# A change to a kernel

A Trainium2 kernel in raw Bass. Each change is traced through the code before it is run; then its result is given, and at the end why.

## The inputs

From the reference program:

~~~python
D_MODEL = 1024
BATCH = 1
SEQ = 256
DEPTH = 2
NORM_EPS = 1e-6
D_FF = 2816
FFN_RES_SCALE = 0.5
CONV_K = 4
SSD_HEADS = 16
SSD_HEAD_DIM = 64
SSD_WIDTH = SSD_HEADS * SSD_HEAD_DIM
SSD_GROUPS = 2
SSD_STATE = 128
SSD_CHUNK = 128
SSD_XBC = SSD_WIDTH + 2 * SSD_GROUPS * SSD_STATE
LRU_WIDTH = 1024
LRU_BLOCKS = 16
LRU_BLOCK_DIM = LRU_WIDTH // LRU_BLOCKS
LRU_C = 8.0
HYB_IN = SSD_WIDTH + SSD_XBC + SSD_HEADS + LRU_WIDTH + LRU_WIDTH
HYB_SPLITS = (SSD_WIDTH,
              SSD_WIDTH + SSD_XBC,
              SSD_WIDTH + SSD_XBC + SSD_HEADS,
              SSD_WIDTH + SSD_XBC + SSD_HEADS + LRU_WIDTH)
HYB_OUT = SSD_WIDTH + LRU_WIDTH
DIFF_HEADS = 8
DIFF_HEAD_DIM = 64
DIFF_WIDTH = DIFF_HEADS * 2 * DIFF_HEAD_DIM
Q_BLOCK = 128
ROPE_THETA = 500000.0
ROT_DIM = DIFF_HEAD_DIM // 4
N_EVEN = (DEPTH + 1) // 2
N_ODD = DEPTH // 2
kernel_name = "hybrid_ssd_rglru_diffattn_macaron"
~~~

The reference program's inputs, by name, type and shape:

~~~text
x: float32 [1, 256, 1024]
norm_ff1: float32 [2, 1024]
ffn1_gate: float32 [2, 1024, 2816]
ffn1_up: float32 [2, 1024, 2816]
ffn1_down: float32 [2, 2816, 1024]
norm_mix: float32 [2, 1024]
norm_ff2: float32 [2, 1024]
ffn2_gate: float32 [2, 1024, 2816]
ffn2_up: float32 [2, 1024, 2816]
ffn2_down: float32 [2, 2816, 1024]
hyb_w_in: float32 [1, 1024, 4624]
ssd_conv_w: float32 [1, 4, 1536]
ssd_conv_b: float32 [1, 1536]
ssd_dt_bias: float32 [1, 16]
ssd_a_log: float32 [1, 16]
ssd_d: float32 [1, 16]
ssd_norm: float32 [1, 1024]
lru_conv_w: float32 [1, 4, 1024]
lru_conv_b: float32 [1, 1024]
lru_w_ra: float32 [1, 16, 64, 64]
lru_b_ra: float32 [1, 1024]
lru_w_ix: float32 [1, 16, 64, 64]
lru_b_ix: float32 [1, 1024]
lru_lambda: float32 [1, 1024]
hyb_w_out: float32 [1, 2048, 1024]
dif_w_qkv: float32 [1, 1024, 3072]
dif_lq1: float32 [1, 64]
dif_lk1: float32 [1, 64]
dif_lq2: float32 [1, 64]
dif_lk2: float32 [1, 64]
dif_subln: float32 [1, 128]
dif_w_o: float32 [1, 1024, 1024]
final_norm: float32 [1024]
~~~

## The kernel

This version passes the check below. Parts that the changes do not touch are left out, as marked.

~~~python
import math
from contextlib import ExitStack
import numpy as np
import concourse.bass as bass
from concourse import mybir
P = 128
D, T, FF = 1024, 256, 2816
DT, FT = D // P, FF // P
TC = T // P
F32, F32R, BF16 = mybir.dt.float32, mybir.dt.float32r, mybir.dt.bfloat16
# ... lines 11 to 18 stand in the diff
XBC, LW = 1536, 1024
NX, NL = XBC // P, LW // P
HEADS, HD = 16, 64
AH = 8
COL_Z, COL_XBC, COL_DT = 0, 1024, 2560
COL_GATE, COL_XB = 2576, 3600
LAMBDA_INIT = 0.8 - 0.6 * math.exp(-0.3 * 1)
MASKED = -3.0e38
SQRT_UP = 2.0 ** 40
PHASES = [("ffn", 0), ("hyb", 0), ("ffn", 1), ("ffn", 2), ("att", 0), ("ffn", 3)]
PAIRS = {"ffn": FT + DT, "hyb": 18 + DT, "att": 12 + DT // 2}
# ... lines 30 to 40 left out
NCON = _at
# ... lines 42 to 48 left out
def trunk(nc, a, out, phases=PHASES):
    ctx = ExitStack()
    with ctx:
        def sb(name, shape, dt=F32):
            return ctx.enter_context(nc.sbuf_tensor(name, shape, dt))
        def sem(name):
            return ctx.enter_context(nc.semaphore(name))
        raw = sb("raw", [P, RING, SLOT])
        whi = sb("whi", [P, RING, SLOT], F32R)
        wlo = sb("wlo", [P, RING, SLOT], F32R)
        h = sb("h", [P, DT, T])
        xn = sb("xn", [P, DT, 2, T], F32R)
        hid = sb("hid", [P, FT, 2, T], F32R)
# ... lines 62 to 66 left out
        con = sb("con", [P, NCON])
        eps = sb("eps", [P, 1])
        arena = sb("arena", [P, 16272])
# ... lines 70 to 72 left out
        psum = ctx.enter_context(nc.psum_tensor("psum", [P, 8, 512], F32))
        banks = [psum[:, i, :] for i in range(8)]
        scores_ps = psum[:, 5:7, :]
        def cst(name):
            lo_, hi_ = CON[name]
            return con[:, lo_:hi_]
        ones = cst("ones")
        s_vec = sem("s_vec")
        s_ones = sem("s_ones")
        s_const = sem("s_const")
# ... lines 83 to 89 stand in the diff
        s_whi = sem("s_whi")
        s_wlo = sem("s_wlo")
        s_blk = sem("s_blk")
        s_h = sem("s_h")
        s_hr = sem("s_hr")
        s_xhi = sem("s_xhi")
        s_xlo = sem("s_xlo")
        s_sq = sem("s_sq")
# ... lines 98 to 111 left out
        s_gu = sem("s_gu")
        s_cor = sem("s_cor")
# ... lines 114 to 123 left out
            first.append(first[-1] + PAIRS[kind])
        def hidden_before(n):
            return FT * sum(1 for kind, _ in phases[:n] if kind == "ffn")
        gu = arena[:, 0:1024].rearrange("p (b g t) -> p b g t", b=2, g=2)
        act_g = arena[:, 1024:1536].rearrange("p (b t) -> p b t", b=2)
        hu = arena[:, 1536:2048].rearrange("p (b t) -> p b t", b=2)
        cor = arena[:, 2048:3072].rearrange("p (b g t) -> p b g t", b=2, g=2)
        fin = arena[:, 4096:4096 + DT * T].rearrange("p (d t) -> p d t", d=DT)
# ... lines 132 to 174 stand in the diff
            dve.tensor_tensor(wlo[:, s, 0:k * P], raw[:, s, 0:k * P], whi[:, s, 0:k * P].bitcast(F32),
                              ALU.subtract).then_inc(s_wlo, 1)
        def multiply(pe, b, s, k, x, k0, acc, start=True, stop=True, need=None, part=None):
            hi, lo = tile_of(whi, s, k), tile_of(wlo, s, k)
            pe.wait_ge(s_whi, b + 1)
            for j in part or range(k):
                t = k0 + j
                if need:
                    need(t)
                pe.matmul(acc, hi[:, j, :], x[:, t, 0, :], start=start and j == 0, stop=False)
                pe.matmul(acc, hi[:, j, :], x[:, t, 1, :], start=False, stop=False)
            pe.wait_ge(s_wlo, b + 1)
            for j in part or range(k):
                mm = pe.matmul(acc, lo[:, j, :], x[:, k0 + j, 0, :], start=False, stop=stop and j == k - 1)
            if j == k - 1:
                mm.then_inc(s_blk, 1)
        def multiply_wide(pe, b, s, k, x, k0, acc, start=True, stop=True, need=None, part=None, rounded_done=None,
                          rest=None):
            hi, lo = tile_of(whi, s, k), tile_of(wlo, s, k)
            pe.wait_ge(s_whi, b + 1)
            own = rest is not None
            rest = rest if own else acc[:, T:2 * T]
            for j in part or range(k):
                t = k0 + j
                if need:
                    need(t)
                mm = pe.matmul(acc, hi[:, j, :], x[:, t, :, :], start=start and j == 0,
                               stop=own and stop and j == k - 1)
            if rounded_done is not None:
                mm.then_inc(rounded_done, 1)
            pe.wait_ge(s_wlo, b + 1)
            for j in part or range(k):
                mm = pe.matmul(rest, lo[:, j, :], x[:, k0 + j, 0, :], start=own and start and j == 0,
                               stop=stop and j == k - 1)
            if j == k - 1:
                mm.then_inc(s_blk, 1)
        def early_tiles(n):
            late = 2 if n and phases[n - 1][0] == "att" else 1
            return range(0, DT - late), range(DT - late, DT)
        def wide(g, m):
            return banks[(2 + m, m)[g]]
        def rest_of(g):
            return banks[5 + g][:, 0:T]
# ... lines 218 to 223 stand in the diff
            return banks[pair % 2][:, :].rearrange("p (g t) -> p g t", g=2)
        def convert_hi(act, pair, k):
            for b in (2 * pair, 2 * pair + 1):
                split_hi(act, b, b % RING, k, b // RING)
# ... lines 228 to 236 stand in the diff
        def plain(split):
            split()
        def read_out(eng, pair):
            if pair < 0:
                return
            n = max(m for m in range(len(phases)) if first[m] <= pair)
            kind, j = phases[n][0], pair - first[n]
            inner = {"ffn": FT, "hyb": 18, "att": 12}[kind]
            if j >= inner:
                eng.wait_ge(s_h, DT * n + {"ffn": j - inner + 1, "hyb": j - inner - 1, "att": 2 * (j - inner + 1)}[kind])
            elif kind == "ffn":
                eng.wait_ge(s_gu, hidden_before(n) + j + 1)
            elif kind == "hyb":
                eng.wait_ge(s_pr, j + 1)
            elif j < AH:
# ... lines 252 to 254 left out
        def fresh(eng, n, d):
            if n == 0:
                eng.wait_ge(s_x[max(i for i, (k0, _) in enumerate(PARTS) if k0 <= d)], 16)
            else:
                eng.wait_ge(s_h, DT * (n - 1) + d + 1)
        def residual_hi(act, n, d):
            fresh(act, n, d)
            w = norm_weight(phases, n) + d
            if n == len(phases):
                act.activation(fin[:, d, :], h[:, d, :], ACT.Copy, scale=vec[:, w:w + 1]).then_inc(s_fw, 1)
                return
            act.activation(xn[:, d, 0, :], h[:, d, :], ACT.Copy, scale=vec[:, w:w + 1]).then_inc(s_xhi, 1)
            scalar_square(act, n, d)
        def residual_lo(dve, n, d):
# ... lines 269 to 272 left out
            dve.wait_ge(s_xhi, DT * n + d + 1)
            w = norm_weight(phases, n) + d
            dve.scalar_tensor_tensor(xn[:, d, 1, :], h[:, d, :], vec[:, w:w + 1],
                                     xn[:, d, 0, :].bitcast(F32), ALU.mult, ALU.subtract).then_inc(s_xlo, 1)
            vector_sum(dve, n, d)
        xsq = arena[:, 4096:4096 + DT * T].rearrange("p (d t) -> p d t", d=DT)
        def input_squares(act, d):
            act.activation(xsq[:, d:d + 2, :], h[:, d:d + 2, :], ACT.Square).then_inc(s_xsq, 1)
        def input_sums(dve, step):
            if step < 3:
                dve.wait_ge(s_xsq, step + 2)
                if step:
                    dve.wait_ge(s_xadd, step)
                dve.tensor_tensor(xsq[:, 0:2, :], xsq[:, 0:2, :], xsq[:, 2 * step + 2:2 * step + 4, :],
                                  ALU.add).then_inc(s_xadd, 1)
            else:
                dve.wait_ge(s_xadd, 3)
                dve.tensor_tensor(sumsq[:], xsq[:, 0, :], xsq[:, 1, :], ALU.add).then_inc(s_xadd, 1)
# ... lines 291 to 296 left out
        def residual_square(pool, n, d):
# ... lines 298 to 309 left out
            pool.tensor_tensor(sumsq[:], sumsq[:], sq[:], ALU.add).then_inc(s_acc, 1)
# ... lines 311 to 321 left out
        def vector_sum(dve, n, d):
# ... lines 323 to 326 left out
            dve.tensor_tensor(sumsq[:], sumsq[:], sq_slot(d), ALU.add).then_inc(s_acc, 1)
# ... lines 328 to 330 left out
        def token_sums(pe, n):
            if n:
                pe.wait_ge(s_acc, DT * (squares_before(n) + 1))
                pe.wait_ge(s_rms, n)
                if n == 1:
                    pe.wait_ge(s_const, 32)
            else:
                pe.wait_ge(s_xadd, 4)
                pe.wait_ge(s_ones, 16)
            pe.matmul(sums_bank(n), ones, sumsq[:], start=True, stop=True).then_inc(s_stat, 1)
# ... lines 341 to 345 left out
        def last_sums(pe):
# ... lines 347 to 351 left out
            for c in range(TC):
                mm = pe.matmul(banks[4 + c][:, 0:1], sq[:, c * P:(c + 1) * P], ones[:, 0:1], start=False, stop=True)
            mm.then_inc(s_lsum, 1)
        def last_root(act):
            act.wait_ge(s_lsum, 1)
            act.activation(last_rms, psum[:, 4:4 + TC, 0:1].rearrange("p c t -> p (c t)"), ACT.Sqrt, scale=1.0 / D,
                           bias=eps[:, 0:1]).then_inc(s_lrms, 1)
        def last_spread(pe):
            pe.wait_ge(s_lrb, 1)
            for c in range(TC):
                mm = pe.matmul(banks[6][:, c * P:(c + 1) * P], last_scale[:, c:c + 1].to_broadcast([P, P]), cst("ident"),
                               start=True, stop=True)
            mm.then_inc(s_lbc, 1)
# ... lines 365 to 371 left out
        def reciprocal_of_rows(dve, src, dst, turned, few, semaphore):
            base = turns[0]
            turns[0] += 2
            dve.transpose(turned, src).then_inc(s_turn, 1)
# ... lines 376 to 378 left out
            dve.transpose(blocks_of_32(dst), few.unsqueeze(2).to_broadcast([P, few.shape[1], 32])).then_inc(semaphore, 1)
# ... lines 380 to 382 left out
            reciprocal_of_rows(dve, rms[:], rb[:], rb[:], small[:, 150:158], s_rb)
            dve.wait_ge(s_rb, n + 1)
        def add_residual(dve, n, d, acc, scale):
            dve.wait_ge(s_acc, DT * squares_before(n) + d + 1)
            dve.scalar_tensor_tensor(h[:, d, :], acc, scale, h[:, d, :], ALU.mult, ALU.add).then_inc(s_h, 1)
        def ffn_matrices(i):
            pre = "ffn1" if i % 2 == 0 else "ffn2"
            return [a[f"{pre}_{m}"][i // 2] for m in ("gate", "up", "down")]
# ... lines 391 to 413 stand in the diff
                    load(sp, it * RING + (b0 + 2 * FT + s), s,
# ... lines 415 to 427 stand in the diff
                                  need=need, rounded_done=s_dhi if m else None, rest=rest_of(g))
# ... lines 429 to 467 stand in the diff
            read_out(pe, p1 - 2)
            down(p1, 0, lambda t: pe.wait_ge(s_hlo, hb + t + 1))
            down(p1 + 1, 1)
            with pe.Fori(1, DT // 2) as it:
                for g in range(2):
                    pe.wait_ge(s_h, it * 2 + (DT * n + g - 1))
# ... lines 474 to 482 stand in the diff
            def hidden_hi(q, g, j):
                act.wait_ge(s_hu, q + 1)
                act.activation(hid[:, bass.ds(j, 1), 0, :].rearrange("p a t -> p (a t)"), hu[:, g, :],
                               ACT.Copy).then_inc(s_hhi, 1)
            if n == 0:
                for i, (k0, k1) in enumerate(PARTS):
# ... lines 489 to 521 stand in the diff
                if e < 2:
                    corrections(p0 + FT - 2 + e, e)
                    silu(hb + FT - 2 + e, e)
                    hidden_hi(hb + FT - 2 + e, e, FT - 2 + e)
                else:
                    if n + 1 == len(phases) and e == 2:
                        act.activation(small[:, 4:5], eps[:, 0:1], ACT.Sqrt).then_inc(s_table, 1)
                    residual_hi(act, n + 1, e - 2)
                convert_hi(act, p0 + FT + e, KD)
                if n + 1 < len(phases) and phases[n + 1][0] == "hyb":
                    if e == 3:
                        lambda_exp_of_lru(act)
                    elif e == 4:
                        lambda_ln_of_lru(act)
            def left(d):
                def work(split):
                    residual_hi(act, n + 1, d)
                    split()
                return work
# ... lines 541 to 552 stand in the diff
            def product(q, g):
                dve.wait_ge(s_gn, q + 1)
                dve.wait_ge(s_silu, q + 1)
                dve.tensor_tensor(hu[:, g, :], act_g[:, g, :], gu[:, g, 1, :], ALU.mult).then_inc(s_hu, 1)
            def hidden_lo(q, g, j):
# ... lines 558 to 567 stand in the diff
                hidden_lo(q, g, it * 2 + (g - 2))
            if n == 0:
                for i, (k0, k1) in enumerate(PARTS):
# ... lines 571 to 599 stand in the diff
                if e < 2:
                    q = hb + FT - 2 + e
                    merge(p0 + FT - 2 + e, q, e)
                    normalize(q, e)
                    product(q, e)
                    hidden_lo(q, e, FT - 2 + e)
                else:
                    down_out(dve, n, e - 2)
                convert_lo(dve, p0 + FT + e, KD)
                if n + 1 < len(phases) and phases[n + 1][0] == "hyb":
                    if e == 2:
                        lambda_args(dve)
                    elif e == 4:
                        lambda_u(dve)
                    elif e == 5:
                        lambda_value_of_lru(dve)
            def left(d):
                def work(split):
                    down_out(dve, n, d)
                    split()
                return work
            return [left(DT - 2), left(DT - 1), plain, plain]
        def down_out(dve, n, d):
            p = first[n] + FT + d
            at = hidden_before(n) // FT * DT + d
# ... lines 625 to 627 left out
            acc = wide(0, d % 2)
            dve.scalar_tensor_tensor(h[:, d, :], acc[:, 0:T], 0.5, h[:, d, :], ALU.mult, ALU.add).then_inc(s_hr, 1)
            dve.wait_ge(s_hr, 2 * at + 1)
            dve.scalar_tensor_tensor(h[:, d, :], acc[:, T:2 * T], 0.5, h[:, d, :], ALU.mult, ALU.add).then_inc(s_hr, 1)
            dve.wait_ge(s_blk, 2 * p + 2)
            dve.wait_ge(s_hr, 2 * at + 2)
            dve.scalar_tensor_tensor(h[:, d, :], rest_of(d % 2), 0.5, h[:, d, :], ALU.mult, ALU.add).then_inc(s_h, 1)
# ... lines 635 to 751 left out
        XT_BANK = (4, 2, 7, 7)
# ... lines 753 to 779 left out
        def lambda_u(dve):
            dve.wait_ge(s_lme, 2)
            dve.tensor_scalar(lt[2], lt[1], 1.0, None, ALU.add).then_inc(s_lmu, 1)
# ... lines 783 to 797 left out
        def hyb_weights(pool):
            pool.memset(arena[:, 7168:9216], 0.0).then_inc(s_zero, 1)
# ... lines 800 to 830 left out
        def hyb_tensor(pe, n, i):
            p0 = first[n]
            def dt_product():
                pe.wait_ge(s_wdt, 1)
                for k in range(DT):
                    mm = pe.matmul(banks[3][0:2 * HEADS, :], wdt_parts[:, k, :], xn[:, k, :, :],
                                   start=k == 0, stop=k == DT - 1)
                mm.then_inc(s_dtp, 1)
# ... lines 839 to 842 left out
            def dt_to_tokens():
                pe.wait_ge(s_dtx, 1)
                pe.wait_ge(s_sel, 1)
                for c in range(TC):
                    for g in range(2):
                        mm = pe.matmul(dt_tok[:, c * HEADS:(c + 1) * HEADS], dt_parts[:, g, c * P:(c + 1) * P], part_sum,
                                       start=g == 0, stop=g == 1)
                mm.then_inc(s_dtt, 1)
# ... lines 851 to 857 left out
            def c_dot_b():
                pe.wait_ge(s_xc, 4)
                pe.wait_ge(s_rms, n + 1)
                for g in range(2):
                    bm, cm, out_ = xbc[:, 8 + g, :], xbc[:, 10 + g, :], cb_ps[:, g, :]
                    pe.matmul(out_[:, 0:T], bm[:, 0:P], cm, start=True, stop=True)
                    mm = pe.matmul(out_[:, T:T + P], bm[:, P:T], cm[:, P:T], start=True, stop=True)
                mm.then_inc(s_cbp, 1)
            def x_to_tokens(g):
# ... lines 867 to 872 left out
                for c in range(TC):
                    for m in range(2):
                        mm = pe.transpose(banks[XT_BANK[g]][:, (2 * c + m) * P:(2 * c + m + 1) * P],
                                          xbc[:, 2 * g + m, c * P:(c + 1) * P], ident)
                mm.then_inc(s_xtp, 1)
# ... lines 878 to 905 left out
            def group_sums():
                pe.wait_ge(s_gs, 2 * NL)
                for t in range(NL):
# ... lines 909 to 911 left out
                    mm = pe.matmul(banks[3 + g][:, 0:T], ones, sz[:, t, :], start=t % 4 == 0, stop=t % 4 == 3)
                    if t % 4 == 3:
                        mm.then_inc(s_ysum, 1)
# ... lines 915 to 928 left out
            for j in range(18):
                read_out(pe, p0 + j - 2)
                for m in range(2):
                    b = 2 * (p0 + j) + m
                    for part in early_tiles(n) if j + m == 0 else (None,):
                        multiply(pe, b, b % RING, DT, xn, 0, half(p0 + j, m),
                                 need=(lambda t: pe.wait_ge(s_xlo, DT * n + t + 1)) if j + m == 0 else None, part=part)
# ... lines 936 to 943 left out
            def out_block(k, part=None):
# ... lines 945 to 948 left out
                multiply(pe, b, b % RING, DT, hid, 8 * q, out_sum(d), start=q == 0, stop=q == 1,
                         need=ready if d == 0 else None, part=part)
# ... lines 951 to 960 left out
        def hyb_scalar(act, n, i, before):
# ... lines 962 to 984 left out
            def take_sums():
                act.wait_ge(s_sums, 1)
                act.activation(cs, sum_rows, ACT.Copy).then_inc(s_cs, 1)
                act.activation(tok[:, 2 * HEADS:], sum_tok, ACT.Copy).then_inc(s_tok, 1)
# ... lines 989 to 992 left out
            def take_cb_off():
                act.wait_ge(s_cbp, 1)
                act.activation(cbm[:, :, P:T], cb_ps[:, :, P:T], ACT.Copy).then_inc(s_cbo, 1)
# ... lines 996 to 1049 left out
            def lru_hi(k):
                act.wait_ge(s_yb, k + 1)
                for m in range(2):
                    act.activation(hid[:, 8 + 2 * k + m, 0, :], gate_of(k)[:, m, :], ACT.Copy).then_inc(s_bhi, 1)
# ... lines 1054 to 1060 left out
            def y_hi(t):
                act.wait_ge(s_yn, t + 1)
                act.activation(hid[:, t, 0, :], xbc[:, t, :], ACT.Copy).then_inc(s_yhi, 1)
# ... lines 1064 to 1100 left out
            def left(d):
                def work(split):
                    split()
                    residual_hi(act, n + 1, d)
                return work
# ... lines 1106 to 1114 left out
        def hyb_vector(dve, n, i, before):
            p0 = first[n]
            link = chain(dve, s_sp)
            def scaled(j, dst):
                dve.wait_ge(s_blk, 2 * (p0 + j) + 2)
                dve.tensor_tensor(dst, both(p0 + j), rb2, ALU.mult).then_inc(s_pr, 1)
            def conv_taps(j):
                for k in (2, 1, 0):
                    for m in range(2):
                        o, name, step, c = conv_tile(2 * j + m)
# ... lines 1125 to 1134 left out
            def dt_weights():
                dve.wait_ge(s_hw, 80)
                dve.wait_ge(s_blk, 2 * p0)
                top, rest = (wdt_parts[:, :, HEADS * g:HEADS * g + HEADS] for g in range(2))
# ... lines 1139 to 1172 left out
            def take_cb():
                dve.wait_ge(s_cbp, 1)
                dve.wait_ge(s_cbo, 1)
                blocks = cb_ps[:, :, 0:3 * P].rearrange("p g (c t) -> p g c t", c=3)[:, :, 0:3:2, :]
                dst = cbm.rearrange("p g (c t) -> p g c t", c=3)[:, :, 0:3:2, :]
                dve.tensor_tensor(dst, blocks, tri.unsqueeze(1).unsqueeze(1).to_broadcast([P, 2, 2, P]),
                                  ALU.mult).then_inc(s_cb, 1)
            def take_x(g):
                dve.wait_ge(s_xtp, g + 1)
                src = banks[XT_BANK[g]][:, :].rearrange("p (c q e) -> p c q e", c=TC, q=4)
# ... lines 1183 to 1324 left out
            def left(d):
                def work(split):
                    dve.wait_ge(s_blk, 2 * (p0 + 18) + OUT_BLOCKS.index((d, 1)) + 1)
                    add_residual(dve, n, d, out_sum(d), 1.0)
                    split()
                    residual_lo(dve, n + 1, d)
                return work
            def last(split):
                for d in (DT - 2, DT - 1):
                    dve.wait_ge(s_blk, 2 * (p0 + 18) + OUT_BLOCKS.index((d, 1)) + 1)
# ... lines 1335 to 1391 left out
        on, squares = (places[x].rearrange("p (b k e) -> p b k e", b=2, k=4) for x in ("on", "squares"))
        oss, orms, orb = (small[:, 42 + 8 * k:50 + 8 * k].rearrange("p (b k) -> p b k", b=2) for k in range(3))
        O_BANK, OT_BANK = (2, 5, 6, 2), (4, 4, 3, 5)
        VW = 4 * P
# ... lines 1396 to 1408 left out
        def turn(sp, t):
# ... lines 1410 to 1417 left out
        def att_sync(sp, n, i):
# ... lines 1419 to 1426 left out
            for g in range(2):
                for q in range(4):
                    if q % 2 == 0:
                        turn(sp, 4 + 2 * g + q // 2)
                    sp.wait_ge(s_wlo, b - RING + 1)
                    sp.dma_start(v_tile(raw, b), w[2 * P * q:2 * P * q + 2 * P, 2 * D + VW * g:2 * D + VW * g + VW]
                                 .rearrange("(k p) m -> p k m", p=P)).then_inc(s_raw[b % RING], 16)
# ... lines 1434 to 1437 left out
        def att_tensor(pe, n, i):
# ... lines 1439 to 1442 left out
            def scale_to_tokens():
                pe.wait_ge(s_lame, 1)
                pe.wait_ge(s_rb, n + 1)
                for c in range(TC):
                    mm = pe.matmul(banks[3][:, 2 + c:3 + c], rb[:, c * P:(c + 1) * P], ident[:, 0:1], start=True,
                                   stop=True)
                mm.then_inc(s_rbt, 1)
            def scores(t):
# ... lines 1451 to 1457 left out
                for rows, cols, at_, to in ((0, P, 0, P), (P, T, P, W3)):
                    for c in range(2):
                        q, k = (qr[64 * c:64 * c + 64, t % 2, g, :] for g in range(2))
                        mm = pe.matmul(banks[5 + c][:, at_:to], q[:, rows:rows + P], k[:, 0:cols], start=False,
                                       stop=to == W3)
                mm.then_inc(s_sc, 1)
            def weights_turned(t):
# ... lines 1465 to 1467 left out
                for k in range(3):
                    mm = pe.transpose(banks[7][:, k * P:k * P + P], aa[:, t % 2, k * P:k * P + P], ident)
                mm.then_inc(s_tr, 1)
            def outputs(i):
# ... lines 1472 to 1479 left out
                for m in range(2):
# ... lines 1481 to 1485 left out
                    mm = pe.matmul(o[:, P:T], ats[:, t, T:W3], v1, start=False, stop=True)
                mm.then_inc(s_o, 1)
            def outputs_turned(i):
# ... lines 1489 to 1493 left out
                for k in range(4):
                    mm = pe.transpose(banks[OT_BANK[i]][:, k * P:(k + 1) * P], on[:, i % 2, k, :], ident)
                mm.then_inc(s_ot, 1)
# ... lines 1497 to 1503 left out
            for j in range(AH):
                read_out(pe, p0 + j - 2)
                for m in range(2):
                    b = 2 * (p0 + j) + m
                    for part in early_tiles(n) if j + m == 0 else (None,):
                        multiply(pe, b, b % RING, DT, xn, 0, half(p0 + j, m),
                                 need=(lambda t: pe.wait_ge(s_xlo, DT * n + t + 1)) if j + m == 0 else None, part=part)
# ... lines 1511 to 1514 left out
            def v_block(g, q):
# ... lines 1516 to 1520 left out
                hi, lo = v_tile(whi, b), v_tile(wlo, b)
                pe.wait_ge(s_whi, b + 1)
# ... lines 1523 to 1527 left out
                pe.wait_ge(s_wlo, b + 1)
                for c in range(TC):
                    for k in range(2):
                        mm = pe.matmul(v_bank(n, g, c)[:, 0:VW], xn[:, 2 * q + k, 0, c * P:(c + 1) * P], lo[:, k, :],
                                       start=False, stop=q == 3 and k == 1)
                mm.then_inc(s_blk, 1)
# ... lines 1534 to 1552 left out
            def out_block(k, part=None):
# ... lines 1554 to 1561 left out
                multiply(pe, b, b % RING, DT, hid, 0, out_acc(n, k),
                         need=(lambda t: pe.wait_ge(s_olo, t // 2 + 1)) if k == 0 else None, part=part)
# ... lines 1564 to 1579 left out
        def att_scalar(act, n, i, before):
# ... lines 1581 to 1591 left out
            def take_weights(t):
                act.wait_ge(s_tr, t + 1)
                act.activation(ats[:, t, :], banks[7][:, 0:W3], ACT.Copy).then_inc(s_ats, 1)
            def take_scale():
                act.wait_ge(s_rbt, 1)
                act.activation(rtok, banks[3][:, 2:2 + TC], ACT.Copy).then_inc(s_rtok, 1)
            def take_qk(t):
                act.wait_ge(s_blk, 2 * (p0 + t) + 2)
# ... lines 1600 to 1602 left out
                act.activation(qk[:, t % 2, :, :], both(p0 + t), ACT.Copy).then_inc(s_qraw, 1)
            def take_v(g):
                act.wait_ge(s_blk, 2 * (p0 + AH) + 4 * g + 4)
# ... lines 1606 to 1622 left out
            def output_hi(i):
                act.wait_ge(s_ot, i + 1)
                act.activation(hid[:, 2 * i:2 * i + 2, 0, :], banks[OT_BANK[i]][:, :].rearrange("p (m t) -> p m t", m=2),
                               ACT.Copy, scale=wsub).then_inc(s_ohi, 1)
# ... lines 1627 to 1664 left out
            def left(e):
                def work(split):
                    for m in range(2):
                        residual_hi(act, n + 1, 2 * e + m)
                    split()
                return work
            return [left(2), plain, left(3), plain]
        def att_vector(dve, n, i, before):
# ... lines 1673 to 1680 left out
            def lambda_value():
                dve.wait_ge(s_lame, 1)
                dve.tensor_tensor(lam, lexp[:, 0:1], lexp[:, 1:2], ALU.subtract).then_inc(s_lam, 1)
                dve.wait_ge(s_lam, 2)
                dve.tensor_scalar(lam, lam, LAMBDA_INIT, None, ALU.add).then_inc(s_lam, 1)
# ... lines 1686 to 1692 left out
            def rope(t):
# ... lines 1694 to 1703 left out
                dve.tensor_tensor(qr[:, t % 2, :, :], t1, t2, ALU.add).then_inc(s_qr, 1)
# ... lines 1705 to 1711 left out
            def head_weights(t):
# ... lines 1713 to 1722 left out
                for qb, (lo, hi) in enumerate(QB):
                    link(dve.tensor_scalar(tmp[:, lo:hi], pr[:, b, 1, lo:hi], rc[:, b, 2 * qb + 1:2 * qb + 2], lam,
                                           ALU.mult, ALU.mult))
                    link(dve.scalar_tensor_tensor(aa[:, b, lo:hi], pr[:, b, 0, lo:hi], rc[:, b, 2 * qb:2 * qb + 1],
                                                  tmp[:, lo:hi], ALU.mult, ALU.subtract))
# ... lines 1728 to 1735 left out
            def output_lo(i):
                dve.wait_ge(s_ohi, i + 1)
                dve.scalar_tensor_tensor(hid[:, 2 * i:2 * i + 2, 1, :],
                                         banks[OT_BANK[i]][:, :].rearrange("p (m t) -> p m t", m=2), wsub,
                                         hid[:, 2 * i:2 * i + 2, 0, :].bitcast(F32), ALU.mult,
                                         ALU.subtract).then_inc(s_olo, 1)
            def split_out(k):
                b = 2 * (p0 + 12) + k
                split_lo(dve, b, b % RING, DT)
# ... lines 1745 to 1753 left out
            begin_lo(dve, p0, DT, before)
# ... lines 1755 to 1774 left out
            def out_pair(e, between=lambda: None):
                p = p0 + 12 + e
                dve.wait_ge(s_blk, 2 * p + 2)
# ... lines 1778 to 1784 left out
            def left(e):
                def work(split):
                    out_pair(e)
                    split()
                return work
            return [left(2), left(3), plain, plain]
# ... lines 1791 to 1795 left out
        def _(sp):
            for n, (kind, i) in enumerate(phases):
                {"ffn": ffn_sync, "hyb": hyb_sync, "att": att_sync}[kind](sp, n, i)
            for i, (d0, d1) in enumerate(OUTS):
# ... lines 1800 to 1803 left out
        def _(pe):
            pe.wait_ge(s_warm, 1)
            for i in range(WARM):
                pe.matmul(banks[7][:, 0:T], rb[:, 0:P], rb[:], start=True, stop=True)
            for n, (kind, i) in enumerate(phases):
                {"ffn": ffn_tensor, "hyb": hyb_tensor, "att": att_tensor}[kind](pe, n, i)
            last_sums(pe)
            last_spread(pe)
        @block.scalar
        def _(act):
# ... lines 1814 to 1819 stand in the diff
                before = {"ffn": ffn_scalar, "hyb": hyb_scalar, "att": att_scalar}[kind](act, n, i, before)
            nothing = lambda: None
            for left in before[:2]:
                left(nothing)
            last_square(act)
            for left in before[2:]:
                left(nothing)
            last_root(act)
        @block.vector
        def _(dve):
# ... lines 1830 to 1832 left out
            before = []
            for n, (kind, i) in enumerate(phases):
                before = {"ffn": ffn_vector, "hyb": hyb_vector, "att": att_vector}[kind](dve, n, i, before)
            for left in before:
                left(lambda: None)
# ... lines 1838 to 1845 left out
        def _(pool):
            for n in range(len(phases) + 1):
                for d in range(DT) if n else ():
                    residual_square(pool, n, d)
                if n == 0:
                    pool.wait_ge(s_gu, 4)
# ... lines 1852 to 1859 left out
def tables():
    con = np.zeros((P, NCON), np.float32)
    def put(name, v):
        con[:, CON[name][0]:CON[name][1]] = v
# ... lines 1864 to 1872 left out
    for c in range(P // hd):
        for r in range(half):
            lo, hi = c * hd + r, c * hd + half + r
            cos[lo] = cos[hi] = np.cos(ang[:, r])
            sin[lo] = sin[hi] = np.sin(ang[:, r])
            sin[lo] = -sin[lo]
    put("cos", cos)
    put("sin", sin)
    return con
def kernel(**inputs):
# ... lines 1883 to 1891 left out
    arrays = {
# ... lines 1893 to 1896 left out
        "con": tables(),
# ... lines 1898 to 1907 left out
~~~

## The check

Each version is built for the chip and then run in the instruction-level simulator with its race detector on. The run must end, and the outputs must be finite and agree with the reference within bounds. A version can fail by a data race, a semaphore race, a deadlock, NaN or inf, wrong values, a read of memory that it has not written, or a refusal by the build. The simulator fills memory that was never written with NaN and refuses most reads of bytes that still belong to an earlier tile. The race detector takes semaphore waits and drains, with what follows from them, as order. Queue order serves between TensorE's matmuls and transposes, except in the row-tile case below; on another engine it does not order a compute instruction's write after an earlier compute instruction's read, whatever the distance. It also counts as data races, when nothing orders them, two engines on one PSUM bank and 32-partition quadrant, reads included; two matmuls from different row tiles of one tiling mode into one bank and quadrant; and two Pool instructions in which different Q7 cores both read or both write the same 16 partitions, the cores being counted from each operand's start partition. A wait on an engine's compute instruction covers its earlier compute instructions. Most reads of SBUF or PSUM bytes last written under another tensor's name are refused, padding included.

## Change 1, to the kernel above

~~~diff
--- before.py
+++ after.py
@@ -11,8 +11,9 @@
 ALU, ACT, AX = mybir.AluOpType, mybir.ActivationFunctionType, mybir.AxisListType.X
 EPS = 1e-6
 RING = 4
-WARM = 5
-PARTS = ((0, 2), (2, 4), (4, 6), (6, 7), (7, 8))
+WARM = 4
+PARTS = ((0, 1), (1, 2), (2, 4), (4, 6), (6, 8))
+STAGED = 9216
 KD = FT // 2
 SLOT = KD * P
 SLOT_IN = DT * P
@@ -83,7 +84,7 @@
         s_x = [sem(f"s_x{i}") for i in range(len(PARTS))]
         s_eps = sem("s_eps")
         s_raw = [sem(f"s_raw{i}") for i in range(RING)]
-        s_part = [sem(f"s_part{i}") for i in range(len(PARTS) - 1)]
+        s_part = [sem(f"s_part{i}") for i in range(len(PARTS))]
         s_dhi = sem("s_dhi")
         s_phi = sem("s_phi")
         s_plo = sem("s_plo")
@@ -132,43 +133,58 @@
         rb2 = rb[:].unsqueeze(1).to_broadcast([P, 2, T])
         def tile_of(buf, s, k):
             return buf[:, s, 0:k * P].rearrange("p (k m) -> p k m", k=k)
-        def load(sp, b, s, src, k, ring_full=True):
-            if ring_full and not (isinstance(b, int) and b < RING):
+        def load(sp, b, s, src, k):
+            if isinstance(b, int) and b < 3 * RING:
+                sp.wait_ge(s_wlo, RING)
+            else:
                 sp.wait_ge(s_wlo, b - RING + 1)
             sp.dma_start(tile_of(raw, s, k), src).then_inc(s_raw[s], 16)
         LAST = len(PARTS) - 1
+        X_BY_SYNC = 2
         OUTS = ((0, 1), (1, 2), (2, 4), (4, 6), (6, 8))
         def part_of(buf, i):
             k0, k1 = PARTS[i]
-            return buf[:, 0:2, k0 * P:k1 * P]
+            return buf[:, 0:RING, k0 * P:k1 * P]
         def load_part(sp, i, gate, up):
             k0, k1 = PARTS[i]
-            for s, w in enumerate((gate, up)):
-                sp.dma_start(tile_of(raw, s, DT)[:, k0:k1, :], w[k0 * P:k1 * P, 0:P]
-                             .rearrange("(k p) m -> p k m", p=P)).then_inc(s_part[i] if i < LAST else s_raw[s], 16)
+            for k in range(k0, k1):
+                for s, w in enumerate((gate, up)):
+                    dst = raw[:, s:RING:2, k * P:(k + 1) * P]
+                    src = w[k * P:(k + 1) * P, 0:2 * P].rearrange("p (b m) -> p b m", b=2)
+                    sp.dma_start(dst, src).then_inc(s_part[i], 16)
         def part_hi(act, i):
+            act.wait_ge(s_part[i], 32 * (PARTS[i][1] - PARTS[i][0]))
             if i < LAST:
-                act.wait_ge(s_part[i], 32)
                 act.activation(part_of(whi, i), part_of(raw, i), ACT.Copy).then_inc(s_phi, 1)
             else:
-                act.wait_ge(s_raw[0], 16)
-                act.wait_ge(s_raw[1], 16)
-                act.activation(part_of(whi, i), part_of(raw, i), ACT.Copy).then_inc(s_whi, 2)
+                act.activation(part_of(whi, i), part_of(raw, i), ACT.Copy).then_inc(s_whi, RING)
         def part_lo(dve, i):
             src, top = part_of(raw, i), part_of(whi, i).bitcast(F32)
             if i < LAST:
                 dve.wait_ge(s_phi, i + 1)
                 dve.tensor_tensor(part_of(wlo, i), src, top, ALU.subtract).then_inc(s_plo, 1)
             else:
-                dve.wait_ge(s_whi, 2)
-                dve.tensor_tensor(part_of(wlo, i), src, top, ALU.subtract).then_inc(s_wlo, 2)
+                dve.wait_ge(s_whi, RING)
+                dve.tensor_tensor(part_of(wlo, i), src, top, ALU.subtract).then_inc(s_wlo, RING)
+        def staged(s):
+            return arena[:, STAGED + s * SLOT_IN:STAGED + (s + 1) * SLOT_IN]
+        def load_staged(sp, s, w, c):
+            sp.dma_start(staged(s).rearrange("p (k m) -> p k m", k=DT),
+                         w[:, c:c + P].rearrange("(k p) m -> p k m", p=P)).then_inc(s_raw[s], 16)
+        def staged_hi(act, s):
+            act.wait_ge(s_blk, s + 1)
+            act.wait_ge(s_raw[s], 16)
+            act.activation(whi[:, s, 0:SLOT_IN], staged(s), ACT.Copy).then_inc(s_whi, 1)
+        def staged_lo(dve, s):
+            dve.wait_ge(s_whi, RING + s + 1)
+            dve.tensor_tensor(wlo[:, s, 0:SLOT_IN], staged(s), whi[:, s, 0:SLOT_IN].bitcast(F32),
+                              ALU.subtract).then_inc(s_wlo, 1)
         def load_x(sp, i, k0, k1):
             tiles = slice(k0, k1)
             sp.dma_start(h[:, tiles, :], a["xT"].rearrange("(d p) t -> p d t", p=P)[:, tiles, :]).then_inc(s_x[i], 16)
-        def split_hi(act, b, s, k, turn, ring_full=True):
-            if ring_full and not (isinstance(b, int) and b < RING):
-                act.wait_ge(s_blk, b - RING + 1)
-            act.wait_ge(s_raw[s], turn * 16 + 16)
+        def split_hi(act, b, s, k, turn):
+            act.wait_ge(s_blk, b - RING + 1)
+            act.wait_ge(s_raw[s], turn * 16)
             act.activation(whi[:, s, 0:k * P], raw[:, s, 0:k * P], ACT.Copy).then_inc(s_whi, 1)
         def split_lo(dve, b, s, k):
             dve.wait_ge(s_whi, b + 1)
@@ -218,6 +234,9 @@
         def wide_parts(g):
             pair = psum[:, 2:4, :] if g == 0 else psum[:, 0:2, :]
             return pair[:, :, 0:T], pair[:, :, T:2 * T]
+        def third_parts(g):
+            pair = psum[:, 6:8, :]
+            return pair[:, :, 0:T], pair[:, :, T:2 * T]
         def half(pair, m):
             return banks[pair % 2][:, m * T:(m + 1) * T]
         def both(pair):
@@ -228,9 +247,9 @@
         def convert_lo(dve, pair, k):
             for b in (2 * pair, 2 * pair + 1):
                 split_lo(dve, b, b % RING, k)
-        def begin_hi(act, p0, k, before, ring_full=True):
+        def begin_hi(act, p0, k, before):
             for b, left in zip(range(2 * p0, 2 * p0 + RING), before):
-                left(lambda: split_hi(act, b, b % RING, k, b // RING, ring_full))
+                left(lambda: split_hi(act, b, b % RING, k, b // RING))
         def begin_lo(dve, p0, k, before):
             for b, left in zip(range(2 * p0, 2 * p0 + RING), before):
                 left(lambda: split_lo(dve, b, b % RING, k))
@@ -391,23 +410,25 @@
         def ffn_sync(sp, n, i):
             gate, up, down = ffn_matrices(i)
             b0 = 2 * first[n]
-            def gate_up(it, ring_full):
+            def gate_up(it):
                 for s in range(RING):
                     c = it * (2 * P) + (s // 2) * P
                     load(sp, it * RING + (b0 + s), s,
-                         (gate, up)[s % 2][:, bass.ds(c, P)].rearrange("(k p) m -> p k m", p=P), DT, ring_full)
+                         (gate, up)[s % 2][:, bass.ds(c, P)].rearrange("(k p) m -> p k m", p=P), DT)
             if n == 0:
                 for i, (k0, k1) in enumerate(PARTS):
-                    load_x(sp, i, k0, k1)
+                    if i < X_BY_SYNC:
+                        load_x(sp, i, k0, k1)
                     load_part(sp, i, gate, up)
-                for s, w in ((2, gate), (3, up)):
-                    load(sp, s, s, w[:, P:2 * P].rearrange("(k p) m -> p k m", p=P), DT)
-                sp.dma_start(con[:, 0:P], a["con"][:, 0:P]).then_inc(s_ones, 16)
-                gate_up(1, True)
+                for s in range(RING):
+                    load_staged(sp, s, (gate, up)[s % 2], 2 * P + (s // 2) * P)
+                    if s == 1:
+                        sp.dma_start(con[:, 0:P], a["con"][:, 0:P]).then_inc(s_ones, 16)
+                gate_up(2)
                 sp.dma_start(con[:, P:NCON], a["con"][:, P:NCON]).then_inc(s_const, 16)
                 sp.dma_start(heads[:], a["heads"]).then_inc(s_const, 16)
-            with sp.Fori(2 if n == 0 else 0, FT // 2) as it:
-                gate_up(it, True)
+            with sp.Fori(3 if n == 0 else 0, FT // 2) as it:
+                gate_up(it)
             with sp.Fori(0, DT // 2) as it:
                 for s in range(RING):
                     rows = down[(s % 2) * KD * P:(s % 2 + 1) * KD * P, :]
@@ -415,13 +436,13 @@
                          rows[:, bass.ds(it * (2 * P) + (s // 2) * P, P)].rearrange("(k p) m -> p k m", p=P), KD)
         def ffn_tensor(pe, n, i):
             p0, p1, hb = first[n], first[n] + FT, hidden_before(n)
-            def gate_up(p, g, need=None, before_up=lambda: None):
+            def gate_up(p, g, need=None, before_up=lambda: None, acc=None):
                 for m in range(2):
                     if m == 1:
                         before_up()
                     for part in early_tiles(n) if need and m == 0 else (None,):
-                        multiply_wide(pe, p * 2 + m, 2 * g + m, DT, xn, 0, wide(g, m), need=need if m == 0 else None,
-                                      part=part)
+                        multiply_wide(pe, p * 2 + m, 2 * g + m, DT, xn, 0, acc[m] if acc else wide(g, m),
+                                      need=need if m == 0 else None, part=part)
             def down(p, g, need=None):
                 for m in range(2):
                     multiply_wide(pe, p * 2 + m, 2 * g + m, KD, hid, m * KD, wide(0, g), start=m == 0, stop=m == 1,
@@ -429,39 +450,49 @@
             def zero_products(count):
                 for _ in range(count):
                     pe.matmul(banks[7][:, 0:P], rb[:, 0:P], rb[:, 0:P], start=True, stop=True)
-            def first_pair():
-                hi, lo = (part.rearrange("p s (k m) -> p s k m", k=DT) for part in (whi[:, 0:2, 0:SLOT_IN], wlo[:, 0:2, 0:SLOT_IN]))
+            def first_pairs():
+                hi, lo = (buf[:, 0:RING, 0:SLOT_IN].rearrange("p s (k m) -> p s k m", k=DT) for buf in (whi, wlo))
+                def rounded(blocks, tiles):
+                    for b in blocks:
+                        for t in tiles:
+                            pe.wait_ge(s_xlo, t + 1)
+                            pe.matmul(wide(b // 2, b % 2), hi[:, b, t, :], xn[:, t, :, :], start=t == 0, stop=False)
+                def rests(blocks, tiles):
+                    for b in blocks:
+                        for t in tiles:
+                            mm = pe.matmul(wide(b // 2, b % 2)[:, T:2 * T], lo[:, b, t, :], xn[:, t, 0, :], start=False,
+                                           stop=t == DT - 1)
+                        if t == DT - 1:
+                            mm.then_inc(s_blk, 1)
                 for i, (k0, k1) in enumerate(PARTS):
                     tiles = range(k0, k1)
                     if i == 0:
-                        for d in range(k1):
-                            pe.wait_ge(s_xhi, d + 1)
-                            zero_products(2)
-                    elif i == 1:
+                        pe.wait_ge(s_xhi, 1)
                         zero_products(2)
-                        pe.wait_ge(s_xlo, k1)
-                        zero_products(2)
-                    pe.wait_ge(*((s_phi, i + 1) if i < LAST else (s_whi, 2)))
-                    for m in range(2):
-                        for t in tiles:
-                            pe.wait_ge(s_xlo, t + 1)
-                            pe.matmul(wide(0, m), hi[:, m, t, :], xn[:, t, :, :], start=t == 0, stop=False)
-                    pe.wait_ge(*((s_plo, i + 1) if i < LAST else (s_wlo, 2)))
-                    for m in range(2):
-                        for t in tiles:
-                            mm = pe.matmul(wide(0, m)[:, T:2 * T], lo[:, m, t, :], xn[:, t, 0, :], start=False, stop=t == DT - 1)
-                        if i == LAST:
-                            mm.then_inc(s_blk, 1)
+                    if i < LAST:
+                        pe.wait_ge(s_phi, i + 1)
+                        rounded(range(RING), tiles)
+                        pe.wait_ge(s_plo, i + 1)
+                        rests(range(RING), tiles)
+                    else:
+                        pe.wait_ge(s_whi, RING)
+                        rounded(range(0, 2), tiles)
+                        pe.wait_ge(s_wlo, RING)
+                        rests(range(0, 2), tiles)
+                        rounded(range(2, RING), tiles)
+                        rests(range(2, RING), tiles)
             if n:
                 read_out(pe, p0 - 2)
                 gate_up(p0, 0, lambda t: pe.wait_ge(s_xlo, DT * n + t + 1), lambda: read_out(pe, p0 - 1))
                 token_sums(pe, n)
                 gate_up(p0 + 1, 1)
             else:
-                first_pair()
-                zero_products(5)
-                gate_up(p0 + 1, 1, before_up=lambda: token_sums(pe, n))
-            with pe.Fori(1, FT // 2) as it:
+                first_pairs()
+                gate_up(p0 + 2, 0, acc=(banks[6], banks[7]))
+                token_sums(pe, n)
+                pe.wait_ge(s_gu, 2)
+                gate_up(p0 + 3, 1)
+            with pe.Fori(1 if n else 2, FT // 2) as it:
                 for g in range(2):
                     pe.wait_ge(s_gu, it * 2 + (hb + g - 1))
                     gate_up(it * 2 + (p0 + g), g)
@@ -474,9 +505,9 @@
                     down(it * 2 + (p1 + g), g)
         def ffn_scalar(act, n, i, before):
             p0, t0, hb = first[n], 2 * first[n] // RING, hidden_before(n)
-            def corrections(p, g):
+            def corrections(p, g, parts=wide_parts):
                 act.wait_ge(s_blk, p * 2 + 2)
-                act.activation(cor[:, g, :, :], wide_parts(g)[1], ACT.Copy).then_inc(s_cor, 1)
+                act.activation(cor[:, g, :, :], parts(g)[1], ACT.Copy).then_inc(s_cor, 1)
             def silu(q, g):
                 act.wait_ge(s_gn, q + 1)
                 act.activation(act_g[:, g, :], gu[:, g, 0, :], ACT.Silu).then_inc(s_silu, 1)
@@ -489,33 +520,29 @@
                     for d in range(k0, k1):
                         residual_hi(act, 0, d)
                     part_hi(act, i)
-                for d in (0, 2, 4):
-                    input_squares(act, d)
-                split_hi(act, 2, 2, DT, 0)
+                input_squares(act, 0)
+                input_squares(act, 2)
+                staged_hi(act, 0)
+                corrections(p0, 0)
+                staged_hi(act, 1)
+                corrections(p0 + 1, 1)
+                input_squares(act, 4)
                 input_squares(act, 6)
-                split_hi(act, 3, 3, DT, 0)
-                corrections(p0, 0)
-                split_hi(act, 4, 0, DT, 1)
+                staged_hi(act, 2)
+                staged_hi(act, 3)
                 token_rms(act, n)
-                split_hi(act, 5, 1, DT, 1)
-                corrections(p0 + 1, 1)
-                silu(hb, 0)
-                hidden_hi(hb, 0, 0)
-                split_hi(act, 6, 2, DT, 1)
-                split_hi(act, 7, 3, DT, 1)
-                split_hi(act, 8, 0, DT, 2)
-                silu(hb + 1, 1)
-                hidden_hi(hb + 1, 1, 1)
+                for g in range(2):
+                    silu(hb + g, g)
+                    hidden_hi(hb + g, g, g)
             else:
                 begin_hi(act, p0, DT, before)
                 token_rms(act, n)
             for it in range(1 if n else 2, FT // 2):
                 for g in range(2):
                     for m in range(2):
-                        if n or it * 4 + 2 * g + m != 8:
-                            split_hi(act, it * 4 + (2 * p0 + 2 * g + m), 2 * g + m, DT, it + t0)
+                        split_hi(act, it * 4 + (2 * p0 + 2 * g + m), 2 * g + m, DT, it + t0)
                         if m == 0:
-                            corrections(it * 2 + (p0 - 2 + g), g)
+                            corrections(it * 2 + (p0 - 2 + g), g, third_parts if n == 0 and (it, g) == (2, 0) else wide_parts)
                     silu(it * 2 + (hb - 2 + g), g)
                     hidden_hi(it * 2 + (hb - 2 + g), g, it * 2 + (g - 2))
             for e in range(DT):
@@ -541,12 +568,12 @@
             return [left(DT - 2), plain, left(DT - 1), plain]
         def ffn_vector(dve, n, i, before):
             p0, hb = first[n], hidden_before(n)
-            def merge(p, q, g, early=False):
+            def merge(p, q, g, early=False, parts=wide_parts):
                 dve.wait_ge(s_blk, p * 2 + 2)
                 if not early:
                     dve.wait_ge(s_hlo, q - 1)
                 dve.wait_ge(s_cor, q + 1)
-                dve.tensor_tensor(gu[:, g, :, :], wide_parts(g)[0], cor[:, g, :, :], ALU.add).then_inc(s_gu, 1)
+                dve.tensor_tensor(gu[:, g, :, :], parts(g)[0], cor[:, g, :, :], ALU.add).then_inc(s_gu, 1)
             def normalize(q, g):
                 dve.wait_ge(s_gu, q + 1)
                 dve.tensor_tensor(gu[:, g, :, :], gu[:, g, :, :], rb2, ALU.mult).then_inc(s_gn, 1)
@@ -558,10 +585,10 @@
                 dve.wait_ge(s_hhi, q + 1)
                 v = hid[:, bass.ds(j, 1), :, :].rearrange("p a b t -> p (a b) t")
                 dve.tensor_tensor(v[:, 1, :], hu[:, g, :], v[:, 0, :].bitcast(F32), ALU.subtract).then_inc(s_hlo, 1)
-            def step(it, g, early=False):
+            def step(it, g, parts=wide_parts):
                 q = it * 2 + (hb - 2 + g)
                 split_lo(dve, it * 4 + (2 * p0 + 2 * g), 2 * g, DT)
-                merge(it * 2 + (p0 - 2 + g), q, g, early)
+                merge(it * 2 + (p0 - 2 + g), q, g, False, parts)
                 normalize(q, g)
                 split_lo(dve, it * 4 + (2 * p0 + 2 * g + 1), 2 * g + 1, DT)
                 product(q, g)
@@ -571,29 +598,28 @@
                     for d in range(k0, k1):
                         residual_lo(dve, 0, d)
                     part_lo(dve, i)
+                staged_lo(dve, 0)
+                merge(p0, hb, 0, True)
+                staged_lo(dve, 1)
+                merge(p0 + 1, hb + 1, 1, True)
                 input_sums(dve, 0)
                 input_sums(dve, 1)
-                split_lo(dve, 2, 2, DT)
+                staged_lo(dve, 2)
                 input_sums(dve, 2)
                 input_sums(dve, 3)
-                split_lo(dve, 3, 3, DT)
-                merge(p0, hb, 0, True)
-                split_lo(dve, 4, 0, DT)
+                staged_lo(dve, 3)
                 token_scale(dve, n)
-                normalize(hb, 0)
-                split_lo(dve, 5, 1, DT)
-                merge(p0 + 1, hb + 1, 1, True)
-                product(hb, 0)
-                hidden_lo(hb, 0, 0)
-                split_lo(dve, 6, 2, DT)
-                normalize(hb + 1, 1)
-                split_lo(dve, 7, 3, DT)
-                product(hb + 1, 1)
-                hidden_lo(hb + 1, 1, 1)
+                for g in range(2):
+                    normalize(hb + g, g)
+                for g in range(2):
+                    product(hb + g, g)
+                    hidden_lo(hb + g, g, g)
+                step(2, 0, third_parts)
+                step(2, 1)
             else:
                 begin_lo(dve, p0, DT, before)
                 token_scale(dve, n)
-            with dve.Fori(2 if n == 0 else 1, FT // 2) as it:
+            with dve.Fori(3 if n == 0 else 1, FT // 2) as it:
                 for g in range(2):
                     step(it, g)
             for e in range(DT):
@@ -1814,6 +1840,8 @@
             act.dma_start(vec[:], a["vec"]).then_inc(s_vec, 16)
             act.wait_ge(s_eps, 1)
             act.activation(small[:, 0:1], eps[:, 0:1], ACT.Sqrt).then_inc(s_table, 1)
+            for i in range(X_BY_SYNC, len(PARTS)):
+                load_x(act, i, *PARTS[i])
             act.wait_ge(s_vec, 16)
             before = []
             for n, (kind, i) in enumerate(phases):
~~~

### Trace

1. Hunks in order.
   - WARM becomes 4, PARTS has five new ranges, and STAGED = 9216.
   - `s_part` gets a fifth semaphore.
   - `load` drops `ring_full` and waits `s_wlo >= RING` for integer b < 12.
   - `part_of` and `load_part` cover slots 0 to 3. `part_hi` and `part_lo` raise `s_whi` and `s_wlo` by 4 at the last part.
   - `staged`, `load_staged`, `staged_hi` and `staged_lo` bring blocks 4 to 7 through arena columns. `split_hi` now waits `turn * 16`.
   - `third_parts` names banks 6 and 7.
   - `begin_hi` loses its flag.
   - `ffn_sync` stages four blocks, calls `gate_up(2)`, and starts its loop at 3.
   - `ffn_tensor` has `first_pairs`, pair 2 on banks 6 and 7, then `token_sums`, a wait `s_gu >= 2`, pair 3, and a loop from 2.
   - The scalar and vector first phases are reordered, and DVE peels `step(2, 0)` and `step(2, 1)`.
   - The scalar queue loads x parts 2 to 4.

2. Space and shapes. `staged(3)` ends at 9216 + 4·1024 = 13312, inside 16272 columns. The nearby printed arena uses end at 3072, at 6144 (`xsq`, `fin`) and at 9216 (the Pool memset of 7168:9216), so none of these overlaps it. `part_of(buf, i)` is [P, 4, n·128], inside SLOT = 1408. The DMA destination `raw[:, s:RING:2, k*P:(k+1)*P]` is [P, 2, 128]. The source `w[k*P:(k+1)*P, 0:2*P]` rearranged is also [P, 2, 128]. Slot 0 gets gate columns 0:128 and slot 2 gets gate 128:256, with up in slots 1 and 3. That matches blocks 0 to 3.

3. Part counts. Each k issues two DMAs, +32. The wait is `32 * (k1 - k0)`: 32, 32, 64, 64, 64. Each is the full total of its own semaphore, so no subset of increments can meet it. PARTS covers tiles 0 to 7. `s_x[i]` for i < 2 comes from SP and for 2 to 4 from ACT, one DMA each, and `fresh` waits 16. The ACT loads precede its first `residual_hi`, so that side does not block.

4. Do the raw counts still agree with `turn * 16`? Slot 0: blocks 0 to 3 no longer touch `s_raw`. Block 4 (staged) brings it to 16, and block 8 to 32. `split_hi` for block 8 has turn 2 and waits 32, and block 12 waits 48. The totals agree. Any `s_raw` wait in omitted attention or hybrid lines cannot be checked here.

5. Is raw slot s free when block 8 + s is loaded? `gate_up(2)` forms integers 8, 9, 10, 11, all under 12, so each waits `s_wlo >= 4`. That value comes from the last `part_lo`, which followed `s_whi >= 4`. Both engines have then read raw for every part, since DVE also waited on `s_phi` for the earlier parts. The bytes are free. Blocks 4 to 7 live in the arena and need nothing from raw.

6. The same loads also increment a semaphore. SP's order is `load_staged(0)`, `load_staged(1)`, the ones DMA, `load_staged(2)`, `load_staged(3)`, then `wait_ge(s_wlo, 4)` and `load(8)`, with `.then_inc(s_raw[0], 16)`. Does anything ensure that `load_staged(0)` has completed, and that ACT has passed its wait for it, before `load(8)` is issued?
   - `s_wlo = 4` depends on `part_lo(4)`, then `part_hi(4)`, then `s_part[4] >= 64`. None of these waits on `s_raw`.
   - The wait on `s_raw[0] >= 16` is in `staged_hi(act, 0)`, which comes after `part_hi(4)` and also needs `s_blk >= 1`. Nothing makes SP wait for it. SP would have to wait for `s_whi` or `s_wlo` at 5.
   - So both DMAs may be in flight on `s_raw[0]`, and `act.wait_ge(s_raw[s], 16)` can be met partly or wholly by the increments of block 8.

7. Could queue order on SP close that? The Trainium skill's DMA page says completion is not FIFO per issuing engine. It warns that two DMAs in flight sharing one semaphore let a wait pass before the first has fully landed. For these increments the check takes only waits and drains, with what follows from them, as order. The same holds for slots 1, 2 and 3: loads 9, 10 and 11 again wait only for 4. In the old `load`, b = 4 waited `s_wlo >= 1`, which follows ACT's passed `s_raw[0] >= 16` wait, so successive increments were separated. That separation is gone for the pairs (4, 8), (5, 9), (6, 10) and (7, 11). Looped loads, b = 12 onward, wait `s_wlo >= b - 3` = 9 and are separated again.

8. PE order. `first_pairs` puts blocks 0 and 1 on banks 2 and 3, and blocks 2 and 3 on banks 0 and 1. `start` is set only at t = 0, and the rests accumulate on columns T:2T already written by the wide product. `s_blk` goes 1, 2, 3, 4. Pair 2 uses banks 6 and 7. Bank 7's dummy products are earlier TensorE work. Pair 3 reuses banks 0 and 1 after `s_gu >= 2`, and that merge waited for `s_cor >= 2`. Loop trip 2 waits `s_gu` 3 then 4; the last trip, it = 10, waits 19 and 20. Each bank pair is drained in time. `sums_bank` is in left-out lines.

9. Is there a wait cycle? ACT: `staged_hi(0)` needs `s_blk` 1, corrections need 2, `staged_hi(1)` 2, corrections 4, and `staged_hi(2)` and `staged_hi(3)` need 3 and 4. DVE: `staged_lo(s)` waits `s_whi` 5 to 8. PE pair 2 needs `s_wlo` 6, then `token_sums` needs `s_xadd` 4, after all four squares. `token_rms` then proceeds, and `normalize` follows `token_scale`. Block 8 needs `s_blk >= 5`, met by pair 2. `step(2, 0)` merges with `s_hlo >= 1`, already reached. No cycle appears.

10. Buffer reuse in the peel. `corrections` for pair 2 rewrites `cor[:, 0]` after ACT's `silu(hb)` waited on `s_gn`, which follows the first merge. `merge` of pair 2 rewrites `gu[:, 0]` after `s_hlo >= 1`, past the silu and product of q = 0. `whi` slot 0 is rewritten by block 4 after `s_blk >= 1`, and `wlo` slot 0 by DVE after `s_whi >= 5`, which carries that condition.

11. Weighing. Data placement, banks and counts hold in the printed lines. The unordered `s_raw[s]` increments of blocks 4 + s and 8 + s against the wait for 16 exist on every schedule, because no wait relates them. They come early in phase 0. A stale read of `staged(s)` would be its consequence, and the race report on the semaphore names it first. The forecast is a semaphore race on `s_raw`.

Verdict before the run: it fails with a semaphore race (chance of passing: 7 in 100).

### Result

The version failed with a semaphore race.

~~~text
SemaphoreRace: Activation (I-5077) waits for semaphore $109 s_raw0 >= 16, which can be met by SP (I-70) (incremented it to 16) and also by SP (I-76) (incremented it to 32): on hardware the wait may pass after either.
~~~

## Trying a fix

Steps 6 and 7 found this fault. I-5077 is the wait in `staged_hi(act, 0)`, I-70 the DMA of `load_staged` for block 4, and I-76 the `load` of block 8. The repair makes SP wait until ACT has raised `s_whi` for block `b - RING`, likewise for slots 1 to 3.

~~~diff
--- before.py
+++ after.py
@@ -137,4 +137,5 @@
             if isinstance(b, int) and b < 3 * RING:
                 sp.wait_ge(s_wlo, RING)
+                sp.wait_ge(s_whi, b - RING + 1)
             else:
                 sp.wait_ge(s_wlo, b - RING + 1)
~~~

Loads 8 to 11 now wait for `s_whi` 5 to 8, each raised by an ACT instruction behind its `s_raw[s] >= 16` wait, so their increments are ordered. No count changes. Staged conversions need only earlier loads, so no cycle forms; the ones DMA is already issued. The remaining risk is a fault this race hid, likely in left-out lines such as `sums_bank` or the attention reads of `s_raw`. A pass is more likely than not. Chance of passing: 70 in 100.

The patched version passed the check.

The pass confirms that waiting for `s_whi` at 5 to 8 orders the increments of blocks 8 to 11 behind Activation's waits; the patched version was not run on a chip. The patch cures the fault. It gives up an overlap: those loads, and the table DMAs queued behind them, now wait for the staged conversions and so for `s_blk` 1 to 4. The risk in `sums_bank` and the attention lines was a guess at left-out lines.

## Why change 1 failed

The message reports the fault that the Trainium skill's DMA page warns of when two DMAs in flight share a semaphore. The rule for a `>=` wait on DMA increments is that an increment that the wait did not count is safe only if ordered after the wait or after the increments that it counted. Before the change, `load` waited for block `b - RING` to be converted, which separated the two.

A chip could be harmed: increments from block 8's engines can fill the count while part of `staged(0)` is stale. Not run.

The trace in hindsight. The forecast was right. Step 6 decided it, and step 7 extended it to all four slots and closed the queue-order escape. The last sentence of step 6's second bullet is too strict: SP could also wait for `s_raw[0] >= 16` itself before `load(8)`, since the later increments would then be ordered after those that ACT's wait counts.

Step 5 rightly found the raw bytes free, so the fault is in the semaphore and not in the slots. Step 4's totals hold too, and the patched version keeps them.

Steps 2, 4 and 8 left points to unprinted lines: other arena users, later `s_raw` waits and `sums_bank`. The patched version keeps the staging columns, the counts and the bank plan and passes, which settles those doubts for the checker.

To carry over. When a change gives a DMA its own buffer but keeps the old slot's semaphore, check that the next DMA on that semaphore waits for something that follows either the consumer's wait on the first or the first DMA's full completion count, and not only for its destination bytes to be free.
